# A change to a kernel

A Trainium2 kernel in raw Bass. Each change is traced through the code before it is run; then its result is given, and at the end why.

## The inputs

From the reference program:

~~~python
D_MODEL = 1024
BATCH = 1
SEQ = 512
DEPTH = 1
DEC_BATCH = 1
DEC_SEQ = 64
PAST_LEN = 512
CHUNK = 64
N_META = 16
QBLOCK = 128
EPS = 1e-6
D_SSM = 2 * D_MODEL
SSM_HEAD_DIM = 64
SSM_HEADS = D_SSM // SSM_HEAD_DIM
SSM_GROUPS = 8
SSM_HPG = SSM_HEADS // SSM_GROUPS
D_STATE = 128
CONV_W = 4
D_CONV = D_SSM + 2 * SSM_GROUPS * D_STATE
ATTN_HEADS = 16
ATTN_HEAD_DIM = 64
D_ATTN = ATTN_HEADS * ATTN_HEAD_DIM
D_FF = 2816
OFF_XBC = D_SSM
OFF_DT = OFF_XBC + D_CONV
OFF_Q = OFF_DT + SSM_HEADS
OFF_K = OFF_Q + D_ATTN
OFF_V = OFF_K + D_ATTN
OFF_F = OFF_V + D_ATTN
OFF_GS = OFF_F + ATTN_HEADS
OFF_GA = OFF_GS + D_MODEL
D_IN_PROJ = OFF_GA + D_MODEL
kernel_name = 'fox_ssd_gated_hybrid_stream'
~~~

The reference program's inputs, by name, type and shape:

~~~text
x_prompt: float32 [1, 512, 1024]
x_sample: float32 [1, 64, 1024]
cache_k: float32 [1, 1, 512, 16, 64]
cache_v: float32 [1, 1, 512, 16, 64]
cache_logf: float32 [1, 1, 512, 16]
state_ssm: float32 [1, 1, 32, 64, 128]
state_conv: float32 [1, 1, 3, 4096]
meta_tokens: float32 [16, 1024]
norm_ffn1: float32 [1, 1024]
ffn1_w_in: float32 [1, 1024, 5632]
ffn1_w_out: float32 [1, 2816, 1024]
norm_mix: float32 [1, 1024]
w_in: float32 [1, 1024, 11312]
conv_w: float32 [1, 4, 4096]
conv_b: float32 [1, 4096]
dt_bias: float32 [1, 32]
a_log: float32 [1, 32]
d_skip: float32 [1, 32]
f_bias: float32 [1, 16]
ssm_norm: float32 [1, 2048]
w_br_ssm: float32 [1, 2048, 1024]
w_br_attn: float32 [1, 1024, 1024]
w_out: float32 [1, 1024, 1024]
norm_ffn2: float32 [1, 1024]
ffn2_w_in: float32 [1, 1024, 5632]
ffn2_w_out: float32 [1, 2816, 1024]
norm_final: float32 [1024]
~~~

## The kernel

This version passes the check below. Parts that the changes do not touch are left out, as marked.

~~~python
from contextlib import ExitStack, contextmanager
import concourse.bass as bass
from concourse import mybir
F32 = mybir.dt.float32
F32R = mybir.dt.float32r
BF16 = mybir.dt.bfloat16
ALU = mybir.AluOpType
ACT = mybir.ActivationFunctionType
AX = mybir.AxisListType
P = 128
D = 1024
SAMPLE = 64
META = 16
SEQ = 512
PROMPT = META + SEQ
TOK = SAMPLE + PROMPT
PAST = 512
KT = D // P
FF = 2816
HEADS = 16
HD = 64
SSM_HEADS = 32
# ... lines 23 to 34 left out
EPS = 1e-6
# ... lines 36 to 38 left out
TILES = 5
ROWS = [128, 128, 128, 128, TOK - 512]
HALF = TOK // 2
BANK = 512
PC_CONVW, PC_CONVB, PC_NORM, PC_SSMN, PC_STATE, PC_END = 0, 128, 160, 192, 208, 304
NORM_FFN1, NORM_MIX, NORM_FFN2, NORM_FINAL = range(4)
CS_ = 3
CP_ = CS_ + SAMPLE + 3
CW = CP_ + PROMPT
# ... lines 48 to 54 stand in the diff
DENSE_ROWS = [128, 128, 128, 128, DENSE - 512]
class Count:
    def __init__(self, start=0):
# ... lines 58 to 61 left out
    def up(self, k=1):
        self.n += k
        return self()
# ... lines 65 to 77 left out
        self.ffn, self.q, self.into, self.part, self.n, self.fast = ffn, q, into, part, n, fast
# ... lines 79 to 83 left out
        self.at = (2048 if first else 0) if into else (2560 if n % 2 else 0)
def duos_of(ffn):
    d, i, c, out = (FF_TILES - PLAIN_IN[0]) * ffn, FF_TILES * ffn, 0, []
    for part, (_, nt) in enumerate(PARTS):
        for into, count in ((True, nt), (False, 4)):
            for n in range(count):
                fast = into and len(out) >= PLAIN_IN[ffn]
# ... lines 91 to 93 left out
FFN_DUOS = [duos_of(0), duos_of(1)]
UNITS = [2 * sum(not duo.fast for duo in duos) for duos in FFN_DUOS]
ADDED = 8 * len(PARTS)
# ... lines 97 to 100 left out
        self.duo = Count()
        self.uses = [Count(), Count()]
# ... lines 103 to 107 left out
PRIMED = 2
# ... lines 109 to 120 left out
def pieces(duos, ahead=0):
# ... lines 122 to 155 left out
    before = {6: [("rows", 1, 0)] * (g == 0)}
# ... lines 157 to 173 left out
    for at, piece in enumerate(pieces(duos)):
# ... lines 175 to 178 left out
    half = 0
# ... lines 180 to 188 left out
    at = [step[1:3] for step in order].index((0, 2))
    return [("rows", 0, 1)] + order[:at] + [("cache",)] + order[at:]
def gates_window():
    order, half = [], 0
    for at, piece in enumerate(pieces(range(DUOS, DUOS + GATE_DUOS))):
# ... lines 194 to 242 left out
    before = PAST if t == 0 else t * P - SAMPLE
# ... lines 244 to 246 left out
def fox_ssd_hybrid_kernel(nc, x_prompt, x_sample, cache_k, cache_v, cache_logf, state_ssm, state_conv,
# ... lines 248 to 253 left out
    with ctx:
        def sb(name, shape, dt=F32, scope=ctx):
            return scope.enter_context(nc.sbuf_tensor(name, shape, dt))
        def sem(name):
            return ctx.enter_context(nc.semaphore(name))
# ... lines 259 to 268 left out
        raw = sb("raw", [P, 2, KT, 256])
        wh = sb("wh", [P, 2, KT, 256], F32R)
        wl = sb("wl", [P, 2, KT, 256], F32R)
        xah = sb("xah", [P, KT, TOK], F32R)
        xal = sb("xal", [P, KT, TOK], F32R)
        ident = sb("ident", [P, P])
        ones = sb("ones", [P, P])
# ... lines 276 to 278 left out
        par = sb("par", [P, PC_END])
        parh = sb("parh", [P, PC_NORM])
        dsk = sb("dsk", [P, SSM_HEADS])
        tokt = sb("tokt", [P, TILES, P])
        scanm = sb("scanm", [48, TOK])
        epsb = sb("epsb", [P, 1])
        rcol = sb("rcol", [P, 16])
        ps = ctx.enter_context(nc.psum_tensor("ps", [P, 8 * BANK], F32))
        passed, met = sem("passed"), sem("met")
        def bank(b, n, rows=P, at=0):
            return ps[0:rows, b * BANK + at:b * BANK + at + n]
# ... lines 290 to 299 left out
        with ExitStack() as s:
            half = HALF
            F1 = {"half": HALF, "tok": TOK}
# ... lines 303 to 307 left out
            F1["act"] = sb("act1", [P, 2, TOK], F32, s)
            F1["full"] = sb("full1", [P, 2, TOK], F32, s)
            F1["rs"] = sb("rs1", [P, TOK], F32, s)
            F1["ss"] = sb("ss1", [P, TOK], F32, s)
# ... lines 312 to 318 stand in the diff
            xin = sb("xin", [P, TILES, D], F32, s)
            prow = sb("prow", [P, 3, P], F32, s)
        with ExitStack() as s:
# ... lines 322 to 372 left out
                bias = sb("bias", [P, 2, PAST + P + PROMPT], F32, g)
# ... lines 374 to 391 left out
            G2["full"] = sb("full2", [P, 2, DENSE], F32, s)
            G2["act"] = sb("act2", [P, 2, DENSE], F32, s)
            G2["rs"] = sb("rs2", [P, DENSE], F32, s)
# ... lines 395 to 399 left out
                G2["xl"] = G2["xbl"] = sb("xbl2", [P, KT, DENSE], F32R, g)
                with ExitStack() as brief:
                    G2["sq"] = sb("sq2", [P, 2, DENSE], F32, brief)[:, :, :]
# ... lines 403 to 423 left out
        dsk_in = sem("dsk_in")
        par_in, consts, par_T, par_ready = sem("par_in"), sem("consts"), sem("par_T"), sem("par_ready")
        raw_ready = [sem("raw_ready0"), sem("raw_ready1")]
        hi_ready, split_done, key_split = sem("hi_ready"), sem("split_done"), sem("key_split")
        cleared = sem("cleared")
        lin_out, act_free, dve_free = sem("lin_out"), sem("act_free"), sem("dve_free")
        gated, full_ready, xhi_ready, x_ready = sem("gated"), sem("full_ready"), sem("xhi_ready"), sem("x_ready")
        sq_ready, sq_used, ss_ready, ss_summed = sem("sq_ready"), sem("sq_used"), sem("ss_ready"), sem("ss_summed")
# ... lines 432 to 457 left out
        finb_ready = sem("finb_ready")
        wh_part, wl_part, prod_done, snap_ready = sem("wh_part"), sem("wl_part"), sem("prod_done"), sem("snap_ready")
        s1_made, s2_made, s3_made, s4_made = sem("s1_made"), sem("s2_made"), sem("s3_made"), sem("s4_made")
# ... lines 461 to 466 stand in the diff
        win1, wout1, winp = rows_of(ffn1_w_in), rows_of(ffn1_w_out), rows_of(w_in)
        win2, wout2 = rows_of(ffn2_w_in), rows_of(ffn2_w_out)
# ... lines 469 to 478 left out
        base_added = (0, ADDED + 4 * KT)
        before_ffn = (KT, KT + UNITS[0] + 1 + 4 * MID_OUTS + GATE_OUTS + 4 * KT)
        def raw_loads(duo, slots):
            slot = slots[duo.s]
            return 32 * (USES[duo.ffn][slot] + duo.q // 2 + 1)
        def unit_out(duo, u):
            return before_ffn[duo.ffn] + 2 * duo.c + u + 1
        def added_by(duo, u):
            return PRIMED + base_added[duo.ffn] + KT * duo.part + 2 * duo.n + u + 1
        def place_free(duo, duos, p):
# ... lines 489 to 495 stand in the diff
            return lin_out, before_ffn[duo.ffn]
        def space_free(duo, duos):
            if duo.q < 2:
                return lin_out, before_ffn[duo.ffn]
            if not duo.into and duo.n < 2:
                return prod_done, 7 * duos[duo.q - 1 - duo.n].d + (3, 7)[duo.n]
# ... lines 502 to 507 stand in the diff
        USES = [(0, 0), (19 + 1 + 20 + 4 + 2 + 4 + 2, 19 + 20 + 4 + 2 + 4 + 2)]
        block = ctx.enter_context(nc.Block())
        @block.sync
        def _(sp):
            st = Stream()
            def load(slot, parts):
                sp.wait_ge(split_done, st.duo(PRIMED - 1))
                for dst, src in parts:
                    sp.dma_start(dst, src).then_inc(raw_ready[slot], 16)
                st.duo.up()
                st.uses[slot].up()
            def r(slot, k0, k1, c0, c1):
                return raw[:, slot, k0:k1, c0:c1]
# ... lines 521 to 523 left out
            def pair(s, w, c, apart):
                load(s, [(r(s, 0, KT, 0, P), w[:, :, bass.ds(c, P)]),
                         (r(s, 0, KT, P, 256), w[:, :, bass.ds(c + apart, P)])])
            def ffn(e, win, wout, slots):
                for duo in FFN_DUOS[e]:
# ... lines 529 to 541 stand in the diff
            def load_mid(i, n):
                if n >= DUOS:
                    i, n = i + 1, n - DUOS
# ... lines 545 to 669 left out
        def _(pool):
            chain = Count()
            def link(ins):
                ins.then_inc(gch, 1)
                pool.wait_ge(gch, chain.up())
            def settle():
# ... lines 676 to 688 stand in the diff
                    slot = slots[duo.s]
                    before = duos[duo.q - 2] if duo.q > 1 else None
                    pool.wait_ge(raw_ready[slot], raw_loads(duo, slots))
                    pool.wait_ge(wl_part, 2 * duo.d)
                    pool.tensor_tensor(G["sums"][:, 0, :].rearrange("p (k c) -> p k c", k=4), chunk(slot, 2, 1), chunk(slot, 2, 2), ALU.add)\
                        .then_inc(s1_made, 1)
                    pool.wait_ge(s2_made, duo.d + 1)
                    pool.tensor_tensor(chunk(slot, 2, 1), chunk(slot, 1, 1), chunk(slot, 2, 1), ALU.subtract).then_inc(s3_made, 1)
            def input_half(n):
                c = slice(n * D // 2, (n + 1) * D // 2)
                for dst, src in ((xin[0:64, 0, c], x_sample[0, :, c]), (xin[64:80, 0, c], meta_tokens[:, c]),
                                 (xin[80:128, 0, c], x_prompt[0, 0:48, c]),
                                 (xin[:, 1:4, c], x_prompt[0, 48:432, c].rearrange("(t p) c -> p t c", p=P)),
                                 (xin[0:80, 4, c], x_prompt[0, 432:512, c])):
                    pool.dma_start(dst, src).then_inc(x_in[n], 16)
            input_half(0)
# ... lines 705 to 714 stand in the diff
            link(pool.memset(negmask[0:64, 0, 64:80], 0.0))
            link(pool.memset(mask01[:, :, :], 1.0))
            link(pool.affine_select(out=mask01[:, :, :], in_=mask01[:, :, :], compare_op=ALU.is_ge,
                                    fill=0.0, base=0, pattern=[[0, 2], [1, P]], channel_multiplier=-1))
            link(pool.memset(mask01[0:64, 0, 64:128], 0.0))
            link(pool.memset(scanm[:, :], 1.0))
            for c0, _ in CHUNKS:
# ... lines 722 to 727 stand in the diff
            pool.wait_ge(dve_free, PRIMED + ADDED)
            pool.dma_start(h_spill, F1["h"][:, :, :].rearrange("p k t -> p (k t)")).then_inc(h_out, 16)
            for dst, src in ((clf[:, :, :], cache_logf[0, 0].rearrange("(a p) h -> p a h", p=P)),
# ... lines 731 to 733 left out
                pool.dma_start(dst, src).then_inc(t_in, 16)
# ... lines 735 to 739 left out
            nsplit, hparts = Count(SPLITS_MIX), Count()
# ... lines 741 to 815 left out
            for src, t0 in ((os_spill, 0), (os_spill, KT)):
                with looped(pool, 4, [], []) as i:
                    for b in range(2):
                        pool.wait_ge(x_ready, i * 2 + (n + b - 1))
                        settle()
                        to = 0
# ... lines 822 to 827 left out
            for k in range(KT):
                pool.wait_ge(x_ready, n + k + 1)
                to = 0
# ... lines 831 to 837 left out
        def _(act):
            st = Stream()
            chain, full, roots, scaled = Count(), Count(), Count(), Count()
# ... lines 841 to 843 left out
            def link(ins):
                ins.then_inc(ach, 1)
                act.wait_ge(ach, chain.up())
            def split(slot, free_at, cols=256, nk=KT, to=None):
                act.wait_ge(raw_ready[slot], split_uses(slot))
                act.wait_ge(*free_at) if isinstance(free_at, tuple) else act.wait_ge(lin_out, free_at)
                to = slot if to is None else to
                act.activation(wh[:, to, 0:nk, 0:cols], raw[:, slot, 0:nk, 0:cols], ACT.Copy).then_inc(hi_ready, 1)
            def split_quarter(slot, c, free_at, cols):
                if c == 0:
                    act.wait_ge(raw_ready[slot], split_uses(slot))
                    act.wait_ge(lin_out, free_at)
                k = slice(2 * c, 2 * c + 2)
                act.activation(wh[:, slot, k, 0:cols], raw[:, slot, k, 0:cols], ACT.Copy).then_inc(hi_ready if c == 3 else hi_part, 1)
            def split_uses(slot):
                st.uses[slot].up()
                u = st.uses[slot]
                return u.n * 32 if u.i is None or u.per == 0 else u.i * (32 * u.per) + u.n * 32
            def square(m, to=None):
                if m >= 3:
                    act.wait_ge(sq_used, roots.n * (KT - 1) + m - 2)
# ... lines 865 to 875 stand in the diff
            def root(b):
                act.wait_ge(ss_summed, roots.up())
                act.activation(in_quarters(G["rs"][:, :]), spare(b, half), ACT.Sqrt, scale=1.0 / D, bias=epsb[:, 0:1])\
                    .then_inc(root_ready, 1)
            def upper_g(dst, m, which, src):
                act.activation(dst[:, m, 0:2 * half], src, ACT.Copy, scale=par[:, PC_NORM + KT * which + m:PC_NORM + KT * which + m + 1])\
                    .then_inc(xhi_ready, 1)
            def gain(f):
                act.activation(weighted(f), G["h"][:, f, :], ACT.Copy,
                               scale=par[:, PC_NORM + KT * NORM_FINAL + f:PC_NORM + KT * NORM_FINAL + f + 1]).then_inc(sc_ready, 1)
            def scale_back(f):
                act.wait_ge(fin_T, PRIMED + f + 1)
                for t in range(TILES):
                    m = DENSE_ROWS[t]
                    ins = act.activation(ytok[0:m, t, f * P:(f + 1) * P], bank(2 * (f % 4), P, m, at=t * P), ACT.Copy,
                                         scale=rcol[0:m, t:t + 1])
                ins.then_inc(finb_ready, 1)
            def ffn(e, slots, b):
                last = e == 1
                half, duos = G["half"], FFN_DUOS[e]
                actb, full, hh = G["act"], G["full"], G["hh"]
                def upper_x(duo):
                    act.wait_ge(raw_ready[slots[duo.s]], raw_loads(duo, slots))
                    act.wait_ge(*place_free(duo, duos, 1))
                    act.activation(two_places(wh, 0), column(slots[duo.s], 1), ACT.Copy).then_inc(wh_part, 1)
                def upper_y(duo):
                    act.wait_ge(s4_made, duo.d + 1)
                    act.wait_ge(*place_free(duo, duos, 4))
                    act.activation(places(wh, 2, 3), G["sums"][:, :, :].rearrange("p s c -> p (s c)"), ACT.Copy).then_inc(wh_part, 1)
# ... lines 905 to 908 left out
                def upper_plain(duo):
                    act.wait_ge(raw_ready[slots[duo.s]], raw_loads(duo, slots))
                    act.wait_ge(*space_free(duo, duos))
                    act.activation(space(wh, duo), whole(duo, slots), ACT.Copy).then_inc(hi_ready, 1)
                def snap(duo, which):
                    n, before = duo.s, duos[duo.q - 2] if duo.q > 1 else None
                    act.wait_ge(prod_done, 7 * duo.d + (1, 3, 4, 6)[which])
                    if which == 0:
                        if not duos[duo.q - 1].into:
                            act.wait_ge(dve_free, added_by(duos[duo.q - 1], 1))
                        elif before is None:
                            act.wait_ge(xt_made, 4 * e + 4)
# ... lines 921 to 924 left out
                    dst = (halfway(actb[:, n, :], 1, half), halfway(full[:, n, :], 2, half),
                           halfway(actb[:, n, :], 2, half), halfway(full[:, n, :], 1, half))[which]
                    act.activation(dst, bank(duo.b + (1 if which == 1 else 3), half), ACT.Copy).then_inc(snap_ready, 1)
                def silu(duo):
                    act.wait_ge(a_ready, PRIMED + duo.i + 1)
                    act.activation(actb[:, duo.s, :], actb[:, duo.s, :], ACT.Silu).then_inc(gated, 1)
                def hidden_upper(duo):
                    act.wait_ge(hid_made, duo.i + 1)
                    act.activation(hh[:, duo.n, :], full[:, duo.s, :], ACT.Copy).then_inc(hid_hi, 1)
                st.uses[slots[0]].up(len(duos) // 2 - 1)
# ... lines 935 to 944 stand in the diff
                for duo in duos:
                    q, prev = duo.q, duos[duo.q - 1] if duo.q else None
                    after = duos[q + 1] if q + 1 < len(duos) else None
                    if duo.fast:
# ... lines 949 to 955 left out
                        if not after.fast:
                            upper_plain(after)
                        snap(duo, 2)
                        if after.fast:
                            upper_y(after)
# ... lines 961 to 975 stand in the diff
                            hidden_upper(prev)
                        if after is None:
                            if not last:
                                split(0, unit_out(duos[q - 1], 1), cols=48)
                        elif after.fast:
# ... lines 981 to 986 left out
                        for u in range(2):
                            m = 2 * duo.n + u
                            act.wait_ge(dve_free, added_by(duo, u))
                            if not last:
                                upper_g(xuh, m, NORM_MIX, G["h"][:, m, :])
                            square(m, full)
                            if last and m in (5, 6):
                                gain(2 * m - 10)
                                gain(2 * m - 9)
# ... lines 996 to 1028 stand in the diff
            act.wait_ge(ss_summed, roots.up())
            act.activation(rcol[:, 0:4], bank(7, 4, at=504), ACT.Sqrt, scale=1.0 / D, bias=epsb[:, 0:1])
            act.activation(rcol[0:80, 4:5], bank(7, 1, 80, at=508), ACT.Sqrt, scale=1.0 / D, bias=epsb[0:80, 0:1]).then_inc(root_ready, 1)
# ... lines 1032 to 1034 left out
            act.activation(in_halves(tx[:, :]), halves(0, 48), ACT.Copy).then_inc(act_free, 1)
            st.act.up()
            def stage(i, n):
# ... lines 1038 to 1047 left out
                if n < JOBS:
# ... lines 1049 to 1053 left out
                    act.activation(scores(t), scores(t), ACT.Exp, scale=-1.0, bias=mx[0:m, n % 4:n % 4 + 1],
                                   accum_out=rsum[0:m, n % 4:n % 4 + 1]).then_inc(p_ready, 1)
# ... lines 1056 to 1223 left out
            for part, dst in enumerate((xah, G["xbh"], xah)):
                act.wait_ge(lin_out, st.out())
                loads = part < 2
                with looped(act, 2, st.all() + stage, [2, 1, 1, 4, 0, 4] + [2 * loads, 2 * loads]) as i:
                    for n, s in enumerate((1, 0)):
                        split(1 - s, st.out())
                        st.duo.up()
                        for u in range(2):
# ... lines 1232 to 1236 left out
                            else:
                                act.wait_ge(dve_free, PRIMED + st.dve())
                                act.activation(dst[:, bass.ds(m, 1), 0:2 * half], G["h"][:, bass.ds(m, 1), :], ACT.Copy).then_inc(xhi_ready, 1)
            for n, s in enumerate((1, 0, 1, 0)):
                split(1 - s, st.out())
                st.duo.up()
                for u in range(2):
                    st.out.up()
                    st.dve.up()
                    m = 2 * n + u
# ... lines 1247 to 1256 stand in the diff
            act.wait_ge(ss_summed, roots.up())
            act.activation(rcol[:, 0:4], bank(7, 4, at=504), ACT.Sqrt, scale=1.0 / D, bias=epsb[:, 0:1])
            act.activation(rcol[0:64, 4:5], bank(7, 1, 64, at=508), ACT.Sqrt, scale=1.0 / D, bias=epsb[0:64, 0:1]).then_inc(root_ready, 1)
# ... lines 1260 to 1265 left out
        def _(dve):
            st = Stream()
            chain, full, xhi, nsplit = Count(), Count(), Count(), Count()
# ... lines 1269 to 1271 left out
            def link(ins):
                ins.then_inc(dch, 1)
                dve.wait_ge(dch, chain.up())
            def split(slot, cols=256, nk=KT, to=None):
                to = slot if to is None else to
                dve.wait_ge(hi_ready, nsplit.up())
                dve.tensor_tensor(wl[:, to, 0:nk, 0:cols], raw[:, slot, 0:nk, 0:cols], wh[:, to, 0:nk, 0:cols].bitcast(F32), ALU.subtract)\
                    .then_inc(split_done, 1)
# ... lines 1280 to 1288 left out
            def gather(m, of=None):
                dve.wait_ge(sq_ready, squares.up())
                if m == 0:
                    return
                if m > 1:
                    dve.wait_ge(sq_used, roots.n * (KT - 1) + m - 1)
                ins = dve.tensor_tensor(G["ss"][:, :], G["ss"][:, :], (G["sq"] if of is None else of)[:, m % 2, :], ALU.add)
                ins.then_inc(sq_used, 1)
                if m == KT - 1:
                    dve.wait_ge(sq_used, roots.n * (KT - 1) + m)
                    dve.sem_inc(ss_ready, 1)
# ... lines 1300 to 1309 left out
            def input_sums(e, k):
                half, which, m = G["half"], (NORM_FFN1, NORM_FFN2)[e], 2 * k + 1
                g = par[:, PC_NORM + KT * which + m:PC_NORM + KT * which + m + 1]
                gk = (G["act"], G["full"])[k // 2][:, k % 2, :]
                t = [G["xtlf"][:, k, n, :] for n in range(4)]
                dve.wait_ge(xt_first, 4 * e + k + 1)
                for n, (out, of, less) in enumerate(((t[1], 2, t[0]), (t[2], 2, halfway(gk, 2, half)), (t[3], 1, t[1]))):
                    ins = dve.scalar_tensor_tensor(out=out, in0=halfway(G["h"][:, m, :], of, half), scalar=g, in1=less,
                                                   op0=ALU.mult, op1=ALU.subtract)
                    if n == 1:
                        link(ins)
                ins.then_inc(xt_made, 1)
            def input_lower(e, k):
                dve.wait_ge(xt_hi, 4 * e + k + 1)
                dve.tensor_tensor(G["xtl"][:, k, :, :], G["xtlf"][:, k, :, :], G["xth"][:, k, :, :].bitcast(F32), ALU.subtract).then_inc(xt_ready, 1)
            def ffn(e, slots):
# ... lines 1326 to 1337 left out
                def lower_x(duo):
                    dve.wait_ge(wh_part, 2 * duo.d + 1)
                    dve.tensor_tensor(two_places(wl, 0), column(slots[duo.s], 1), two_places(wh, 0).bitcast(F32), ALU.subtract).then_inc(wl_part, 1)
# ... lines 1341 to 1347 left out
                def lower_plain(duo):
                    dve.wait_ge(hi_ready, nsplit.up())
                    dve.tensor_tensor(space(wl, duo), whole(duo, slots), space(wh, duo).bitcast(F32), ALU.subtract).then_inc(split_done, 1)
                def gate_a(duo):
# ... lines 1352 to 1357 left out
                    else:
                        dve.wait_ge(lin_out, unit_out(duo, 0))
                        dve.tensor_tensor(a, halves(duo.b, half=half), rs, ALU.mult).then_inc(a_ready, 1)
                def gate_b(duo):
                    a, b = in_halves(actb[:, duo.s, :]), in_halves(full[:, duo.s, :])
                    if duo.fast:
# ... lines 1364 to 1368 left out
                        dve.tensor_tensor(b, b, a, ALU.mult).then_inc(hid_made, 1)
                    else:
                        dve.wait_ge(lin_out, unit_out(duo, 1))
                        dve.wait_ge(gated, duo.i + 1)
                        dve.tensor_tensor(b, halves(duo.b + 2, half=half), a, ALU.mult).then_inc(hid_made, 1)
                def hidden_lower(duo):
                    dve.wait_ge(hid_hi, duo.i + 1)
                    dve.tensor_tensor(hl[:, duo.n, :], full[:, duo.s, :], hh[:, duo.n, :].bitcast(F32), ALU.subtract).then_inc(hid_ready, 1)
                def add_out(duo, u):
                    hm, scaled = G["h"][:, 2 * duo.n + u, :], actb[:, u, :]
                    dve.wait_ge(lin_out, unit_out(duo, u))
                    link(dve.tensor_tensor(in_halves(scaled), halves(duo.b + 2 * u, half=half), rs, ALU.mult))
                    dve.scalar_tensor_tensor(out=hm, in0=scaled, scalar=0.5, in1=hm, op0=ALU.mult, op1=ALU.add).then_inc(dve_free, 1)
# ... lines 1382 to 1391 stand in the diff
                for duo in duos:
                    q, prev = duo.q, duos[duo.q - 1] if duo.q else None
                    after = duos[q + 1] if q + 1 < len(duos) else None
                    if duo.fast:
# ... lines 1396 to 1402 left out
                        if after.fast:
                            lower_x(after)
                            sum_4(after)
                        else:
                            lower_plain(after)
                        gate_a(duo)
# ... lines 1409 to 1426 stand in the diff
                        if duo.n == 0:
                            gate_b(prev)
                            hidden_lower(prev)
# ... lines 1430 to 1446 left out
                st.out.up(UNITS[e])
                if not last:
                    dve.wait_ge(dve_free, st.dve(PRIMED))
# ... lines 1450 to 1466 stand in the diff
            dve.wait_ge(root_ready, roots.up())
            dve.reciprocal(rcol[:, 0:4], rcol[:, 0:4])
            link(dve.reciprocal(rcol[0:80, 4:5], rcol[0:80, 4:5]))
            dve.tensor_scalar(rcol[:, 8:12], rcol[:, 0:4], 0.5, None, ALU.mult)
            dve.tensor_scalar(rcol[0:80, 12:13], rcol[0:80, 4:5], 0.5, None, ALU.mult).then_inc(rs_ready, 1)
# ... lines 1472 to 1475 left out
            def stage(i, n):
                k = n - 2
                if k >= 0:
# ... lines 1479 to 1482 left out
                    dve.tensor_scalar(otok[0:m, t, HD * hh:HD * hh + HD], bank(7, HD, m, at=256),
                                      rinv[0:m, k % 4:k % 4 + 1], None, ALU.mult).then_inc(o_ready, 1)
# ... lines 1485 to 1507 left out
                            dve.tensor_tensor(F1["full"][:, g % 2, :], F1["h"][:, g, :], F1["rs"][:, :], ALU.mult).then_inc(sc_ready, 1)
# ... lines 1509 to 1511 left out
                            dve.scalar_tensor_tensor(out=xal[:, k, :], in0=F1["full"][:, k % 2, :],
                                                     scalar=par[:, PC_NORM + KT * NORM_MIX + k:PC_NORM + KT * NORM_MIX + k + 1],
                                                     in1=xah[:, k, :].bitcast(F32), op0=ALU.mult, op1=ALU.subtract).then_inc(x_ready, 1)
# ... lines 1515 to 1517 left out
                        link(dve.tensor_tensor(tx[:, :], tx[:, :], F1["rs"][0:48, :], ALU.mult))
# ... lines 1519 to 1651 left out
            G = G2
            dve.wait_ge(split_done, PRIMED + SPLITS_MIX + 4 * DUOS + GATE_DUOS)
            dve.wait_ge(act_free, KT + 1 + 4 * MID_OUTS + GATE_OUTS)
            for part, (hi, lo) in enumerate(((xah, xal), (G["xbh"], G["xbl"]), (xah, xal))):
                with looped(dve, 2, [nsplit, xhi, st.out, st.dve, chain], [2, 4, 4, 4, 4 * (part in (1, 2))]) as i:
                    for n, s in enumerate((1, 0)):
                        split(1 - s)
                        for u in range(2):
# ... lines 1660 to 1665 left out
                            to = hm if part == 0 else in_halves(G["act"][:, 0, :])
# ... lines 1667 to 1691 left out
            dve.wait_ge(dve_free, st.dve(PRIMED))
# ... lines 1693 to 1698 left out
            dve.reciprocal(rcol[0:64, 4:5], rcol[0:64, 4:5]).then_inc(rs_ready, 1)
            dve.wait_ge(rs_ready, roots())
            for f in BY_DVE:
# ... lines 1702 to 1705 left out
                dve.tensor_scalar(ytok[0:64, 4, f * P:(f + 1) * P], pv[0:64, 4, :], rcol[0:64, 4:5], None, ALU.mult).then_inc(fin_ready, 1)
        @block.tensor
        def _(pe):
            st = Stream()
            xr, full, hid, roots = Count(), Count(), Count(), Count()
            half = HALF
            for s in (cst_T, sraw_T, st_ready, yo_ready, yd_ready, yT_T, sf_T, fin_T):
                pe.sem_inc(s, PRIMED)
# ... lines 1714 to 1720 stand in the diff
                        pe.wait_ge(x_ready, tiles_after + k + 1)
                    if before_last is not None and k == nk - 1:
                        before_last()
                    for w, x in ((wh, xh), (wh, xl), (wl, xh)):
# ... lines 1725 to 1730 stand in the diff
                st.out.up()
            def token_tile(slot, t, b, between, xh, xl):
                m = ROWS[t]
# ... lines 1734 to 1741 left out
            def sum_squares(b):
                pe.wait_ge(ss_ready, roots.up())
                for a in range(4):
                    ins = pe.matmul(bank(b + a, half // 2, at=half), ones[:, :], G["ss"][:, a * half // 2:(a + 1) * half // 2],
                                    start=True, stop=True)
                ins.then_inc(ss_summed, 1)
            def ffn(e, G, sums, opening=lambda at: None, closing=None):
                half, duos = G["half"], FFN_DUOS[e]
                xh, xl, hh, hl = G["xh"], G["xl"], G["hh"], G["hl"]
# ... lines 1751 to 1755 left out
                def banks_free(duo):
                    before = duos[duo.q - 2] if duo.q > 1 else None
                    if before is None:
                        pe.wait_ge(dve_free, PRIMED + base_added[e] - (2 if e and duo.q == 0 else 0))
                    elif not before.into:
                        pe.wait_ge(dve_free, added_by(before, 1))
# ... lines 1762 to 1767 left out
                def fast(duo):
                    banks_free(duo)
                    for p, name, b, start in PRODUCTS:
# ... lines 1771 to 1778 left out
                        for k in range(4):
                            for w, low in ((wh, 0), (wh, 1), (wl, 0)):
                                ins = pe.matmul(bank(duo.b + b, half), as_row(w)[:, 512 * p + P * k:512 * p + P * (k + 1)], operand(name, k, low),
# ... lines 1782 to 1799 stand in the diff
                        end = duos[duo.q - 1 - duo.n]
                        if m == 0:
                            pe.wait_ge(hid_ready, end.i)
                        unit(0, u, hh, hl, duo.nt, duo.b + 2 * u, at=duo.at,
                             before_last=(lambda: pe.wait_ge(hid_ready, end.i + 1)) if m == 0 else None)
                st.dve.up(ADDED)
            def turn(out, in_):
# ... lines 1807 to 1813 stand in the diff
            turn(bank(3, 96, at=208), prow[0:96, 2, :]).then_inc(par_T, 1)
# ... lines 1815 to 1835 stand in the diff
            def token_sums(at):
                if at == 17:
                    pe.wait_ge(ss_ready, roots.up())
# ... lines 1839 to 2098 left out
~~~

## The check

Each version is built for the chip and then run in the instruction-level simulator with its race detector on. The run must end, and the outputs must be finite and agree with the reference within bounds. A version can fail by a data race, a semaphore race, a deadlock, NaN or inf, wrong values, a read of memory that it has not written, or a refusal by the build. The simulator fills memory that was never written with NaN and refuses most reads of bytes that still belong to an earlier tile.

## Change 1, to the kernel above

~~~diff
--- before.py
+++ after.py
@@ -48,7 +48,7 @@
 CO = CW - 3
 CHUNKS = [(0, 64), (64, 128), (128, 256), (256, 384), (384, 512), (512, TOK)]
 PARTS = [(0, 6), (6, 6), (12, 6), (18, 4)]
-PLAIN_IN = (2, 1)
+PLAIN_IN = (3, 1)
 FF_TILES = FF // P
 KEPT = [(0, SAMPLE), (SAMPLE + META, TOK)]
 DENSE = TOK - META
@@ -312,7 +312,7 @@
             sb("xt_behind_cv", [P, 1208], F32, s)
             F1["xth"] = sb("xth1", [P, 4, 4, HALF], F32R, s)
             F1["xtl"], F1["xtlf"] = both("xtl1", [P, 4, 4, HALF], s)
-            F1["sq"] = F1["hhf"][:, 4:6, :]
+            sq_junk = F1["hhf"][:, :, :].rearrange("p a n -> p (a n)")[:, 0:3 * D].rearrange("p (b n) -> p b n", b=3)
             F1["xh"], F1["xl"] = xah, xal
         with ExitStack() as s:
             sb("xin_behind_hh", [P, (KT + 6) * TOK], F32, s)
@@ -461,6 +461,8 @@
         c_done, hid_made, hid_hi, hid_ready = sem("c_done"), sem("hid_made"), sem("hid_hi"), sem("hid_ready")
         gk_ready, xt_first, xt_made = sem("gk_ready"), sem("xt_first"), sem("xt_made")
         xt_hi, xt_ready = sem("xt_hi"), sem("xt_ready")
+        first_in, first_hi, first_split, space_part = sem("first_in"), sem("first_hi"), sem("first_split"), sem("space_part")
+        sq_in, col_root, col_ready, row_T, row_ready = sem("sq_in"), sem("col_root"), sem("col_ready"), sem("row_T"), sem("row_ready")
         fin_T, fin_ready, y_out = sem("fin_T"), sem("fin_ready"), sem("y_out")
         def rows_of(w):
             return w[0].rearrange("(k p) n -> p k n", p=P)
@@ -489,7 +491,9 @@
             prev = duos[duo.q - 1]
             if prev.fast:
                 return prod_done, 7 * prev.d + p + 1
-            if p >= (4 if prev.into else 5):
+            if prev.into and p == 4:
+                return space_part, duo.ffn + 1
+            if p > 4:
                 return lin_out, unit_out(prev, 1)
             if prev.q:
                 return lin_out, unit_out(duos[prev.q - 1], 1)
@@ -502,6 +506,11 @@
             return lin_out, unit_out(duos[duo.q - 2], 1)
         def space(w, duo):
             return as_row(w)[:, duo.at:duo.at + 256 * duo.nt]
+        root_rows = ps[:, 0:4 * BANK].rearrange("p (a n) -> p a n", a=4)[:, :, HALF:BANK]
+        def first_half(w, j):
+            return space(w, FFN_DUOS[0][0]).rearrange("p (k c) -> p k c", c=256)[:, :, j * P:(j + 1) * P]
+        def turned(f):
+            return (4, 6, 2)[f % 3]
         def whole(duo, slots):
             return raw[:, slots[duo.s], 0:duo.nt, :].rearrange("p k c -> p (k c)")
         SPLITS_MIX = len(FFN_DUOS[0]) + 2
@@ -529,13 +538,29 @@
                     t0, nt = PARTS[duo.part]
                     s = slots[duo.q % 2]
                     if duo.into:
+                        c = (t0 + duo.n) * P
+                        if e == 0 and duo.q == 0:
+                            sp.dma_start(r(s, 0, KT, 0, P), win[:, :, c:c + P]).then_inc(first_in, 16)
+                            load(s, [(r(s, 0, 4, P, 256), win[:, 0:4, c + FF:c + FF + P]), (r(s, 4, KT, P, 256), win[:, 4:KT, c + FF:c + FF + P])])
+                            continue
                         if e == 0 and duo.q == 1:
+                            sp.dma_start(dsk[:, :], d_skip[0:1, :].to_broadcast([P, SSM_HEADS])).then_inc(dsk_in, 16)
                             sp.wait_ge(x_in[1], 16 * 5)
-                        pair(s, win, (t0 + duo.n) * P, FF)
+                        pair(s, win, c, FF)
                     else:
                         c, m = duo.n * 256, nt // 2
                         load(s, [(r(s, 0, m, 0, 256), wout[:, t0:t0 + m, bass.ds(c, 256)]),
                                  (r(s, m, nt, 0, 256), wout[:, t0 + m:t0 + nt, bass.ds(c, 256)])])
+            for dst, src in (
+                    (prow[:, 0, :], conv_w[0].rearrange("j (t c) -> (j t) c", c=P)),
+                    (prow[0:32, 1, :], conv_b[0].rearrange("(t c) -> t c", c=P)),
+                    (prow[32:40, 1, :], norm_ffn1[0].rearrange("(t c) -> t c", c=P)),
+                    (prow[40:48, 1, :], norm_mix[0].rearrange("(t c) -> t c", c=P)),
+                    (prow[48:56, 1, :], norm_ffn2[0].rearrange("(t c) -> t c", c=P)),
+                    (prow[56:64, 1, :], norm_final.rearrange("(t c) -> t c", c=P)),
+                    (prow[64:80, 1, :], ssm_norm[0].rearrange("(t c) -> t c", c=P)),
+                    (prow[0:96, 2, :], state_conv[0, 0].rearrange("r (t c) -> (r t) c", c=P))):
+                sp.dma_start(dst, src).then_inc(par_in, 16)
             ffn(0, win1, wout1, (0, 1))
             load(0, [(r(0, 0, KT, 0, SSM_HEADS), winp[:, :, OFF_DT:OFF_DT + SSM_HEADS]),
                      (r(0, 0, KT, SSM_HEADS, 48), winp[:, :, OFF_F:OFF_F + HEADS])])
@@ -676,13 +701,21 @@
                 pool.sem_inc(passed, 1)
             pool.sem_inc(z_used, PRIMED)
             def input_first(e, G, k):
-                half = G["half"]
+                half, m, which = G["half"], 2 * k, (NORM_FFN1, NORM_FFN2)[e]
                 gk = (G["act"], G["full"])[k // 2][:, k % 2, :]
+                if e:
+                    pool.wait_ge(dve_free, PRIMED + base_added[1] - KT + m + 1)
+                else:
+                    pool.wait_ge(act_free, m + 1)
+                pool.tensor_scalar(gk, G["h"][:, m, :], par[:, PC_NORM + KT * which + m:PC_NORM + KT * which + m + 1], None, ALU.mult)\
+                    .then_inc(gk_ready, 1)
                 pool.wait_ge(gk_ready, 4 * e + k + 1)
                 pool.tensor_tensor(G["xtlf"][:, k, 0, :], halfway(gk, 2, half), halfway(gk, 1, half), ALU.subtract).then_inc(xt_first, 1)
             def ffn(e, G, slots):
                 duos = FFN_DUOS[e]
-                pool.wait_ge(ss_ready, (1, 3)[e])
+                pool.wait_ge(*((ss_ready, 2) if e else (xt_made, 4)))
+                if e == 0:
+                    pool.wait_ge(sq_in, TILES)
                 for duo in duos:
                     if not duo.fast:
                         continue
@@ -705,10 +738,10 @@
             link(pool.memset(ident[:, :], 0.0))
             link(pool.affine_select(out=ident[:, :], in_=ident[:, :], compare_op=ALU.not_equal, fill=1.0,
                                     base=0, pattern=[[-1, P]], channel_multiplier=1))
+            pool.memset(epsb[:, :], EPS)
+            pool.memset(ones[:, :], 1.0).then_inc(consts, 1)
             input_half(1)
             pool.tensor_copy(identb[:, :], ident[:, :])
-            pool.memset(epsb[:, :], EPS)
-            pool.memset(ones[:, :], 1.0).then_inc(consts, 1)
             link(pool.memset(negmask[:, :, :], 0.0))
             link(pool.affine_select(out=negmask[:, :, :], in_=negmask[:, :, :], compare_op=ALU.is_ge,
                                     fill=-NEG, base=0, pattern=[[0, 2], [-1, P]], channel_multiplier=1))
@@ -722,6 +755,7 @@
                 pool.memset(scanm[0:32, c0:c0 + 1], 0.0)
             pool.memset(scanm[32:48, 64:65], 0.0).then_inc(consts, 1)
             pool.wait_ge(par_ready, 1)
+            pool.wait_ge(consts, 2)
             for k in range(4):
                 input_first(0, F1, k)
             ffn(0, F1, (0, 1))
@@ -865,11 +899,6 @@
                 to = G["sq"] if to is None else to
                 dst = G["ss"][:, :] if m == 0 else to[:, m % 2, :]
                 act.activation(dst, G["h"][:, m, :], ACT.Square).then_inc(sq_ready, 1)
-            def input_tile(e, k, src):
-                m = 2 * k
-                gk = (G["act"], G["full"])[k // 2][:, k % 2, :]
-                which = (NORM_FFN1, NORM_FFN2)[e]
-                act.activation(gk, src, ACT.Copy, scale=par[:, PC_NORM + KT * which + m:PC_NORM + KT * which + m + 1]).then_inc(gk_ready, 1)
             def input_upper(e, k):
                 act.wait_ge(xt_made, 4 * e + k + 1)
                 act.activation(G["xth"][:, k, :, :], G["xtlf"][:, k, :, :], ACT.Copy).then_inc(xt_hi, 1)
@@ -935,10 +964,19 @@
                 st.uses[slots[1]].up(len(duos) // 2)
                 if not last:
                     upper_plain(duos[1])
-                    input_upper(0, 2)
-                    input_upper(0, 3)
-                    for m in range(KT):
-                        square(m)
+                    for t in range(TILES):
+                        if t > 2:
+                            act.wait_ge(sq_in, t - 2)
+                        act.activation(sq_junk[0:ROWS[t], t % 3, :], xin[0:ROWS[t], t, :], ACT.Square, accum_out=rcol[0:ROWS[t], t:t + 1])\
+                            .then_inc(sq_in, 1)
+                    act.wait_ge(sq_in, TILES)
+                    act.activation(rcol[:, 0:4], rcol[:, 0:4], ACT.Sqrt, scale=1.0 / D, bias=epsb[:, 0:1])
+                    act.activation(rcol[0:80, 4:5], rcol[0:80, 4:5], ACT.Sqrt, scale=1.0 / D, bias=epsb[0:80, 0:1]).then_inc(col_root, 1)
+                    for k in range(4):
+                        input_upper(0, k)
+                    act.wait_ge(row_T, 1)
+                    act.activation(G["rs"][:, 0:512].rearrange("p (a n) -> p a n", a=4), root_rows[:, :, 0:P], ACT.Copy)
+                    act.activation(G["rs"][:, 512:TOK], bank(0, TOK - 512, at=half + P), ACT.Copy).then_inc(row_ready, 1)
                 else:
                     input_upper(1, 3)
                     upper_x(duos[1])
@@ -961,15 +999,17 @@
                         silu(duo)
                         snap(duo, 3)
                     elif duo.into:
-                        if q == 0:
+                        if q == 0 and last:
                             root(b)
-                            if after.fast:
-                                upper_y(after)
+                            upper_y(after)
                         silu(duo)
                         if q:
+                            if after.fast:
+                                upper_x(after)
+                            else:
+                                upper_plain(after)
                             hidden_upper(prev)
                             if after.fast:
-                                upper_x(after)
                                 upper_y(after)
                     else:
                         if duo.n == 0:
@@ -996,33 +1036,21 @@
                 st.dve.up(ADDED)
                 st.out.up(UNITS[e])
             G = F1
-            for dst, src in (
-                    (prow[:, 0, :], conv_w[0].rearrange("j (t c) -> (j t) c", c=P)),
-                    (prow[0:32, 1, :], conv_b[0].rearrange("(t c) -> t c", c=P)),
-                    (prow[32:40, 1, :], norm_ffn1[0].rearrange("(t c) -> t c", c=P)),
-                    (prow[40:48, 1, :], norm_mix[0].rearrange("(t c) -> t c", c=P)),
-                    (prow[48:56, 1, :], norm_ffn2[0].rearrange("(t c) -> t c", c=P)),
-                    (prow[56:64, 1, :], norm_final.rearrange("(t c) -> t c", c=P)),
-                    (prow[64:80, 1, :], ssm_norm[0].rearrange("(t c) -> t c", c=P)),
-                    (prow[0:96, 2, :], state_conv[0, 0].rearrange("r (t c) -> (r t) c", c=P))):
-                act.dma_start(dst, src).then_inc(par_in, 16)
-            act.dma_start(dsk[:, :], d_skip[0:1, :].to_broadcast([P, SSM_HEADS])).then_inc(dsk_in, 16)
             act.wait_ge(consts, 1)
-            act.wait_ge(raw_ready[0], 32)
-            st.uses[0].up()
-            act.activation(wh[:, 0], raw[:, 0], ACT.Copy).then_inc(hi_ready, 1)
+            act.wait_ge(first_in, 16)
+            act.activation(first_half(wh, 0), raw[:, 0, :, 0:P], ACT.Copy).then_inc(first_hi, 1)
             act.wait_ge(par_T, 1)
             act.activation(par[:, :], bank(3, PC_END), ACT.Copy).then_inc(par_ready, 1)
             act.wait_ge(par_ready, 1)
             act.mul(parh[:, :], par[:, 0:PC_NORM], 0.5).then_inc(par_ready, 1)
             for f in range(KT):
                 act.wait_ge(lin_out, f + 1)
-                upper_g(xah, f, NORM_FFN1, bank(4 + 2 * (f % 2), TOK))
-                if f % 2 == 0:
-                    input_tile(0, f // 2, bank(4 + 2 * (f % 2), TOK))
-                act.activation(G["h"][:, f, :], bank(4 + 2 * (f % 2), TOK), ACT.Copy).then_inc(act_free, 1)
-                if f in (4, 6):
-                    input_upper(0, f // 2 - 2)
+                upper_g(xah, f, NORM_FFN1, bank(turned(f), TOK))
+                act.activation(G["h"][:, f, :], bank(turned(f), TOK), ACT.Copy).then_inc(act_free, 1)
+                if f == 3:
+                    act.wait_ge(raw_ready[0], 32)
+                    st.uses[0].up()
+                    act.activation(first_half(wh, 1), raw[:, 0, :, P:256], ACT.Copy).then_inc(hi_ready, 1)
             act.wait_ge(act_free, KT)
             ffn(0, (0, 1), 0)
             split(1, st.out())
@@ -1247,10 +1275,8 @@
                     act.wait_ge(dve_free, PRIMED + st.dve())
                     upper_g(G["xbh"], m, NORM_FFN2, G["h"][:, m, :])
                     square(m)
-                    if m % 2 == 0:
-                        input_tile(1, m // 2, G["h"][:, m, :])
-                        if m > 1:
-                            input_upper(1, m // 2 - 1)
+                    if m in (2, 4, 6):
+                        input_upper(1, m // 2 - 1)
             ffn(1, (1, 0), 4)
             gain(4)
             gain(5)
@@ -1382,10 +1408,14 @@
                     st.dve.up()
                 if not last:
                     lower_plain(duos[1])
-                    input_lower(0, 2)
-                    input_lower(0, 3)
-                    for m in range(KT):
-                        gather(m)
+                    input_sums(0, 2)
+                    input_sums(0, 3)
+                    dve.wait_ge(col_root, 1)
+                    link(dve.reciprocal(rcol[:, 0:4], rcol[:, 0:4]))
+                    dve.reciprocal(rcol[0:80, 4:5], rcol[0:80, 4:5]).then_inc(col_ready, 1)
+                    for k in range(4):
+                        input_lower(0, k)
+                    dve.wait_ge(row_ready, 1)
                 else:
                     input_lower(1, 3)
                     lower_x(duos[1])
@@ -1409,18 +1439,20 @@
                         if after.fast:
                             lower_y(after)
                     elif duo.into:
-                        if q == 0:
+                        if q == 0 and last:
                             inverse()
-                        else:
+                        if q:
                             gate_b(prev)
+                            if not after.fast:
+                                lower_plain(after)
                         if after.fast:
                             sum_2(after)
                             sum_4(after)
+                            if q:
+                                lower_x(after)
                         gate_a(duo)
                         if q:
                             hidden_lower(prev)
-                            if after.fast:
-                                lower_x(after)
                         if after.fast:
                             lower_y(after)
                     else:
@@ -1450,17 +1482,20 @@
                     lower_g(xul, xuh, KT - 1, NORM_MIX)
                 gather(KT - 1, full)
             roots, squares, hparts = Count(), Count(), Count()
-            dve.wait_ge(consts, 2)
+            dve.wait_ge(consts, 1)
             G = F1
-            split(0)
+            dve.wait_ge(first_hi, 1)
+            dve.tensor_tensor(first_half(wl, 0), raw[:, 0, :, 0:P], first_half(wh, 0).bitcast(F32), ALU.subtract).then_inc(first_split, 1)
             dve.wait_ge(par_ready, 1)
             for m in range(KT):
                 dve.wait_ge(act_free, m + 1)
                 lower_g(xal, xah, m, NORM_FFN1)
-                if m % 2:
-                    input_sums(0, m // 2)
-                if m in (4, 6):
-                    input_lower(0, m // 2 - 2)
+                if m == 4:
+                    dve.wait_ge(hi_ready, nsplit.up())
+                    dve.tensor_tensor(first_half(wl, 1), raw[:, 0, :, P:256], first_half(wh, 1).bitcast(F32), ALU.subtract)\
+                        .then_inc(split_done, 1)
+                if m in (3, 5):
+                    input_sums(0, (m - 3) // 2)
             ffn(0, (0, 1))
             split(1)
             st.out.up()
@@ -1714,7 +1749,7 @@
             def duo_split():
                 pe.wait_ge(split_done, st.duo(PRIMED + 1))
                 st.duo.up()
-            def unit(slot, j, xh, xl, nk, b, before_last=None, between=lambda at: None, tiles_after=None, at=None):
+            def unit(slot, j, xh, xl, nk, b, before_last=None, between=lambda at: None, tiles_after=None, at=None, part_done=False):
                 at = 2048 * slot if at is None else at
                 for k in range(nk):
                     if tiles_after is not None:
@@ -1725,6 +1760,8 @@
                         for a in range(2):
                             ins = pe.matmul(bank(b + a, half), as_row(w)[:, at + 256 * k + j * P:at + 256 * k + (j + 1) * P], x[:, k, a * half:(a + 1) * half],
                                             start=(k == 0 and w is wh and x is xh), stop=(k == nk - 1 and w is wl))
+                        if k == 1 and w is wl and part_done:
+                            ins.then_inc(space_part, 1)
                         if k == nk - 1 and w is wl:
                             ins.then_inc(lin_out, 1)
                         between(3 * k + (w is wl) + (x is xl or w is wl))
@@ -1782,18 +1819,29 @@
                                                 start=(start and k == 0 and w is wh and low == 0), stop=(k == 3 and w is wl),
                                                 skip_group_check=not start)
                         ins.then_inc(prod_done, 1)
+                def root_out():
+                    pe.wait_ge(col_ready, 1)
+                    for t in range(TILES):
+                        m, to = ROWS[t], (t, half) if t < 4 else (0, half + P)
+                        ins = pe.matmul(bank(to[0], m, at=to[1]), rcol[0:m, t:t + 1].to_broadcast([m, P]), ident[0:m, 0:m], start=True, stop=True)
+                    ins.then_inc(row_T, 1)
                 for duo in duos:
                     if duo.fast:
                         fast(duo)
                         continue
-                    duo_split()
+                    if e or duo.q:
+                        duo_split()
+                    else:
+                        pe.wait_ge(first_split, 1)
                     banks_free(duo)
                     for u in range(2):
+                        if u and not e and duo.q == 0:
+                            duo_split()
                         m = 2 * duo.n + u
                         if duo.into:
                             sum_at = n_at if duo.q == q_at and u == u_at else None
                             unit(0, u, xh, xl, KT, duo.b + 2 * u, tiles_after=xr() - KT if duo.q == u == 0 else None, at=duo.at,
-                                 between=opening if duo.q == u == 0 else lambda now: sum_squares(b) if now == sum_at else None)
+                                 part_done=u == 1 and duos[duo.q + 1].fast, between=opening if duo.q == u == 0 else lambda now: (sum_squares(b) if e else root_out()) if now == sum_at else None)
                             continue
                         if m == KT - 1 and duo.part == len(PARTS) - 1 and closing is not None:
                             closing()
@@ -1807,7 +1855,7 @@
                 k = in_.shape[0]
                 return pe.transpose(out, in_, ident[0:k, 0:k])
             G = F1
-            pe.wait_ge(consts, 2)
+            pe.wait_ge(consts, 1)
             pe.wait_ge(par_in, 16 * 8)
             turn(bank(3, P), prow[:, 0, :])
             turn(bank(3, 80, at=P), prow[0:80, 1, :])
@@ -1815,21 +1863,22 @@
             def feature_tile(f):
                 if f % 4 == 0:
                     pe.wait_ge(x_in[f // 4], 16 * 5)
-                if f >= 2:
-                    pe.wait_ge(act_free, f - 1)
+                if f >= 3:
+                    pe.wait_ge(act_free, f - 2)
                 for t in range(TILES):
-                    ins = turn(bank(4 + 2 * (f % 2), ROWS[t], at=t * P), xin[0:ROWS[t], t, f * P:(f + 1) * P])
+                    ins = turn(bank(turned(f), ROWS[t], at=t * P), xin[0:ROWS[t], t, f * P:(f + 1) * P])
                 ins.then_inc(lin_out, 1)
             def opening(at):
-                if at % 3 == 2 and at // 3 + 2 < KT:
-                    feature_tile(at // 3 + 2)
+                if at % 3 == 2 and at // 3 + 3 < KT:
+                    feature_tile(at // 3 + 3)
                 if at == 3 * KT - 1:
                     pe.wait_ge(act_free, KT)
             feature_tile(0)
             feature_tile(1)
             pe.wait_ge(par_ready, 1)
+            feature_tile(2)
             xr.up(KT)
-            ffn(0, F1, (1, 0, 12, 0), opening)
+            ffn(0, F1, (1, 0, 18, 0), opening)
             xr.up(KT)
             duo_split()
             pe.wait_ge(dve_free, st.dve(PRIMED - 3))
~~~

### Trace

1. The hunks, in order.
 - PLAIN_IN (2,1) to (3,1): in FFN 0, duos 0, 1 and 2 are plain and duo 3 is the first fast one.
 - F1["sq"] goes; sq_junk, [P,3,1024], lies over hhf. New semaphores are added.
 - place_free: place 4 after a plain input duo waits on space_part.
 - New helpers: root_rows (banks 0-3 from column 296), first_half, and turned (banks 4, 6, 2).
 - SP: duo 0's load is cut into first_in and raw_ready; the parameter and dsk DMAs move here from ACT.
 - Pool: input_first now makes gk; ffn's opening wait becomes xt_made 4 plus sq_in, or ss_ready 2; consts moves earlier.
 - ACT: input_tile goes; token-wise squares into rcol, Sqrt, and row copies into rs1 come in; upper_x/upper_plain now stand before hidden_upper.
 - DVE: reciprocals of rcol; lower_plain(after) and lower_x(after) move before gate_a.
 - PE: part_done, root_out, a later duo_split, three feature banks, consts 1.

2. sq_junk. The old slice `hhf[:, 4:6, :]` shows at least 6*592 = 3552 columns, and 3*1024 = 3072 fit. Tile 3 reuses slot 0 after `act.wait_ge(sq_in, 1)`, and tile 4 reuses slot 1 after 2. hidden_upper writes hh later on ACT, after `act.wait_ge(sq_in, TILES)`. xin has landed because ACT has met lin_out 8, and the PE reached that only past x_in[0] and x_in[1].

3. rcol. accum_out fills columns 0-3 on 128 rows and column 4 on 80 rows. Sqrt waits for sq_in 5. DVE links the first reciprocal and increments col_ready with the second. root_out reads `rcol[0:m, t:t+1]` with m = 128 or 80, so no unwritten row is read. With ident as the moving operand, each output row is the transposed column. Epsb is covered by consts 1, which ACT waits for.

4. PSUM in the opening. Before, tiles used banks 4-7, so duo 0 owns 0-3: unit 0 in 0-1, unit 1 in 2-3. Could tile 2 (banks 2-3) overwrite the parameter transposes in bank 3? `pe.wait_ge(par_ready, 1)` stands before feature_tile(2), after ACT's copy. Tile 5 reuses bank 2 after `act_free` 3, which is tile 2's release. Tiles 3..7 go out at steps 2, 5, 8, 11, 14, and step 23 waits for act_free 8 before unit 1 enters banks 2-3.

5. root_out writes columns 296-423 of banks 0-3 and 424-503 of bank 0 during duo 1 (banks 4-7). Does gate_a(0) read these banks meanwhile? DVE first passes `dve.wait_ge(row_ready, 1)`, which ACT signals after row_T, so no. The start=True clears bits in the bank and not data, as the Trainium skill's PSUM page says, so duo 0's sums survive.

6. consts 2 is dropped on DVE and PE. Pool itself now waits for it before input_first, and DVE's `xt_first` wait lies behind that.

7. ss_ready. The first norm's gather is gone, so FFN 1's norm is number 2, which matches `(ss_ready, 2) if e`. ACT, DVE and PE each drop one roots.up() in the printed lines. Pool's gk wait for e = 1, PRIMED + base_added[1] - 8 + m + 1, is the release of h[m] in the last output part.

8. The weight spaces. Duo 2 must stand at 2048 for place 4 to be its k = 0, 1, and duo 1 must differ from duo 0. The lines that choose `first` are left out, so this is not decided here.

9. The FFN 0 order, run by hand. Prologue: ACT does upper_plain(1), squares, roots, input_upper 0-3, waits for row_T, copies rs. DVE does lower_plain(1) (hi_ready 2), input_sums 2-3, reciprocals (col_ready), input_lower, row_ready. The PE, in duo 1 at step 18 of unit 0, waits for col_ready, which depends on none of its later work. This part proceeds.
 Duo 0: DVE runs gate_a(0), giving a_ready PRIMED + 1. ACT runs silu(0), giving gated 1.

10. Duo 1, q = 1, after = duo 2, which is plain under the new PLAIN_IN.
 ACT in order: `silu(duo)`, then `upper_plain(after)`, then `hidden_upper(prev)`. silu(1) opens with `act.wait_ge(a_ready, PRIMED + duo.i + 1)`, i.e. PRIMED + 2, which is gate_a(1)'s increment.
 DVE in order: `gate_b(prev)`, then `if not after.fast: lower_plain(after)`, and only then `gate_a(duo)`. lower_plain(2) opens with `dve.wait_ge(hi_ready, nsplit.up())`. nsplit has counted duo 0's second half (1) and duo 1 (2), so the wait is for 3.

11. Question: can hi_ready reach 3 some other way? ACT has incremented it for first_half(wh, 1) and for upper_plain(1), 2 in all. The third is upper_plain(2)'s, behind silu(1) on ACT's in-order queue. Can a_ready reach PRIMED + 2 otherwise? Its printed increment is gate_a's, behind lower_plain(2) on DVE's in-order queue. ACT waits for DVE and DVE waits for ACT, on every schedule.

12. The same shape recurs at q = 2: DVE's `lower_x(after)` waits for wh_part of upper_x(3), which ACT issues after silu(2), which needs gate_a(2), and that follows lower_x on DVE. Before the change, lower_x stood after gate_a and hidden_lower, and no lower_plain of a third duo existed. For FFN 1, duo 0 has q = 0, so the moved lower_x does not apply there.

13. Weighing. The buffers, banks and counts traced are ordered, apart from the unseen choice of `at`, which could only add a possible race. The circular wait between silu(1)/upper_plain(2) on ACT and lower_plain(2)/gate_a(1) on DVE is certain. The forecast is that the run stops in FFN 0 at duo 1 with ACT at a_ready and DVE at hi_ready.

Verdict before the run: it deadlocks (chance of passing: 4 in 100).

### Result

The version deadlocked.

~~~text
DeadlockException: Deadlock detected!
simulate(): machine quiescent with 10 timeline(s) still parked — deadlock:
  Core 0: DVE waits for ACT, ACT waits for DVE.
  The program has branches, so an instruction said to be still to come may never run.
  Core 0: DVE is stuck at I-5939 (TensorTensor, kernel.py:1376): hi_ready (Sem111) is 2 and must be >= 3. ACT I-2244 (Activation, kernel.py:941) would add 1, but comes 2 instructions after I-2241, where ACT is stuck; 132 more instructions would add to it.
  Core 0: ACT is stuck at I-2241 (Activation, kernel.py:959): a_ready (Sem128) is 3 and must be >= 4. DVE I-5941 (TensorTensor, kernel.py:1386) would add 1, but comes 1 instruction after I-5939, where DVE is stuck; 42 more instructions would add to it.
  Core 0: PL is stuck at I-949 (TensorTensor, kernel.py:729): s2_made (Sem218) is 0 and must be >= 1. DVE I-5948 (TensorTensor, kernel.py:1358) would add 1, but comes 5 instructions after I-5939, where DVE is stuck; 39 more instructions would add to it.
  Core 0: SP is stuck at I-76 (DMACopy, kernel.py:525): split_done (Sem112) is 4 and must be >= 5. PL I-1075 (TensorTensor, kernel.py:787) would add 1, but comes 78 instructions after I-949, where
~~~

## Trying a fix

Steps 10 to 12 found it: ACT stops in silu(1) at `a_ready` 3 of 4, and DVE in lower_plain(2) at `hi_ready` 2 of 3, each ahead of the other's increment. Issuing ACT's `upper_plain(after)` or `upper_x(after)` before `silu(duo)` breaks both circles and keeps DVE's early lower parts.

~~~diff
--- before.py
+++ after.py
@@ -1003,5 +1003,4 @@
                             root(b)
                             upper_y(after)
-                        silu(duo)
                         if q:
                             if after.fast:
@@ -1009,4 +1008,6 @@
                             else:
                                 upper_plain(after)
+                        silu(duo)
+                        if q:
                             hidden_upper(prev)
                             if after.fast:
~~~

ACT now gives `hi_ready` 3 once duo 2 is loaded and duo 0's unit 1 is done; DVE then reaches gate_a(1). At q = 2, upper_x(3) needs only its load and duo 1's unit 1. Increment totals stay. upper_x may now overlap the pool and DVE sums, which within the raw slot likely write only the other half. The left-out choice of `at` for three plain duos remains the main risk, as a race over weight space. Chance of passing: 77 in 100.

The patched version passed the check.

The run confirms that the cycle is gone and shows no race over the weight spaces; it was not run on a chip. The patch cures the fault with one reordering on ACT. `silu(duo)` now also stands behind the load and space waits of `upper_plain(after)` or `upper_x(after)`, an overlap given up. Moving DVE's lower parts behind `gate_a(duo)` was another place. The forecast's fear about `at` was a guess at left-out lines. That within the raw slot the sums write only the other half also rests on lines that are not printed, those of `column` and `chunk` among them.

## Why change 1 failed

The deciding rule is in the code and the message: each engine's queue is in order, and each holds the other's increment behind its own wait. The Trainium skill calls the ScalarE and VectorE queues strict FIFO and lists unsatisfiable semaphore waits as a cause of hangs, so a chip would hang as well (not run). Before the change, duo 1 was followed by a fast duo, and DVE's `lower_x(after)` stood behind `gate_a(duo)`.

The trace in hindsight. The forecast was right; steps 10 and 11 decided it. Step 1 says that `lower_plain(after)` moves before `gate_a`; in the plain branch the diff adds it, and only `lower_x(after)` moves. Step 7 goes beyond the printed code in part: "ACT, DVE and PE each drop one roots.up() in the printed lines" holds for ACT's `root` and PE's `sum_squares`, but the body of DVE's `inverse` is not printed. Step 12's second cycle, `lower_x(after)` against `silu` at q = 2, is real by the order in the code but was never reached; the patched version lacks it, since `upper_x` now precedes `silu`. Step 8 rested on left-out lines, and rightly left its question open.

To carry over. When a step that waits for another engine is added to an in-order queue or moved earlier in it, write out both engines' queues for each case that takes the new order. Check that the other engine's increment does not stand behind a wait on something that now comes later in the first queue.
